# A change to a kernel

A Trainium2 kernel in raw Bass. Each change is traced through the code before it is run; then its result is given, and at the end why.

## The inputs

From the reference program:

~~~python
D_MODEL = 1024
BATCH = 1
SEQ = 256
DEPTH = 2
MEM_LEN = 256
MLA_HEADS = 8
MLA_NOPE_DIM = 64
MLA_ROPE_DIM = 32
MLA_V_DIM = 64
Q_LORA_RANK = 384
KV_LORA_RANK = 256
ROPE_THETA = 10000.0
DIL_HEADS = 8
DIL_HEAD_DIM = 64
DIL_PATTERNS = ((128, 1), (512, 4), (2048, 16))
N_BUCKETS = 32
MAX_DISTANCE = 2048
X_HEADS = 4
X_HEAD_DIM = D_MODEL // X_HEADS
D_FF = 4 * D_MODEL
Q_BLOCK = 128
EPS = 1e-6
MLA_WIDTH = MLA_HEADS * MLA_V_DIM
DIL_WIDTH = DIL_HEADS * DIL_HEAD_DIM
MIX_WIDTH = MLA_WIDTH + DIL_WIDTH
MLA_QK_DIM = MLA_NOPE_DIM + MLA_ROPE_DIM
IN_WIDTH = Q_LORA_RANK + KV_LORA_RANK + MLA_ROPE_DIM + 3 * DIL_WIDTH
DEPTH_2 = 1
D_MIX = D_MODEL
HEAD_DIM = 64
SG_WIDTH = D_MIX // 2
SG_GROUPS = SG_WIDTH // HEAD_DIM
SG_CHUNK = 128
NSA_WIDTH = D_MIX - SG_WIDTH
NSA_HEADS = NSA_WIDTH // HEAD_DIM
NSA_KV_HEADS = 2
NSA_GROUP = NSA_HEADS // NSA_KV_HEADS
KV_WIDTH = NSA_KV_HEADS * HEAD_DIM
N_BRANCH = 3
CMP_BLOCK = 32
CMP_STRIDE = 16
CMP_HIDDEN = 256
SLC_BLOCK = 64
def setup_inputs(seed=0):
    out = dict(first_inputs(seed))
    for name, value in second_inputs(seed + 1).items():
        if name != "x":
            out[name + "_2"] = value
    return out
def setup_inputs(seed=0):
    import zlib
    import numpy as np
    out = dict(_drawn_inputs(seed))
    spreads = {}
    factors = {'norm_mix_g_2': 2.695,
     'sg_ln_g_2': 8.0,
     'sg_ln_b_2': 8.0,
     'sg_b_2': 2.82,
     'q_norm_g_2': 8.0,
     'k_norm_g_2': 8.0,
     'cmp_b1_2': 8.0,
     'cmp_b2_2': 8.0,
     'mix_out_g_2': 3.217,
     'norm_mem_g_2': 8.0,
     'mem_kv_norm_g_2': 8.0,
     'mem_q_norm_g_2': 8.0,
     'mem_k_norm_g_2': 8.0,
     'norm_ffn_g_2': 7.173}
    for name, (base, spread) in spreads.items():
        noise = np.random.default_rng([zlib.crc32(name.encode()), seed]).standard_normal(out[name].shape)
        drawn = base * np.exp(spread * noise) if base else spread * noise
        out[name] = __import__('jax').numpy.asarray(drawn.astype(out[name].dtype))
    for name, factor in factors.items():
        out[name] = (out[name] * factor).astype(out[name].dtype)
    return out
~~~

## The kernel

This version passes the check below. Parts that the changes do not touch are left out, as marked.

~~~python
from contextlib import ExitStack
import numpy as np
import concourse.bass as bass
from concourse import mybir
F32 = mybir.dt.float32
F32R = mybir.dt.float32r
I32 = mybir.dt.int32
ALU = mybir.AluOpType
ACT = mybir.ActivationFunctionType
AX = mybir.AxisListType
P = 128
T = 256
TI = T // P
D = 1024
KD = D // P
EPS = 1e-6
DEPTH = 2
SLAB = 8 * 256
RAW = 2
RING = 3
P_RING, PT_RING = 4, 2
# ... lines 22 to 78 left out
N_CMP = 15
GELU_A, GELU_B = 0.044715, (2 / np.pi) ** 0.5
# ... lines 81 to 87 stand in the diff
    "c_lo": 5, "biased": 12, "neg_max": 16, "pt_v": 8, "o_evac": 8, "rinv": 8, "o_lo": 8,
    "x_part": 12, "x_new": 24, "up_scaled": 16, "h_lo": 16,
# ... lines 90 to 110 stand in the diff
     ("slab", 14), ("turn", 5), ("pv", 4), ("pv", 5)]
    + [("mem", b) for b in range(4)] + [("vturn", 0), ("cscores", 0), ("cscores", 1)]
    + [("scores", u) for u in range(6, 10)] + [("slab", 15), ("sgu", 0), ("sgu", 1), ("slab", 16), ("hs", 4), ("hs", 5),
# ... lines 114 to 123 stand in the diff
    if s < 5:
        return [(f"y{s}", "y_evac", s + 1)]
    if s in (5, 7):
        return [(f"ch{(s - 5) // 2}", "ch_evac", (s - 5) // 2 + 1)]
    if s in (6, 8):
        return []
    if s == 9:
        return [("kc", "kc_evac", 3)]
    if s == 10:
        return [("gates", "gate_exp", 1)]
    if s < 15:
        return [(f"g{s - 11}", "g_evac", s - 10)]
    if s < 17:
        return [(f"mk{s - 15}", "mk_evac", s - 14)]
    if s < 19:
        return [(f"mv{s - 17}", "mv_evac", s - 16)]
    if s < 23:
        return [(f"w{s - 19}", "w_evac", s - 18)]
    if s < 25:
        return [(f"mq{s - 23}", "mq_evac", s - 22)]
    if s < 27:
        return [(f"mo{b}", "w_evac", 5 + b) for b in (2 * (s - 25), 2 * (s - 25) + 1)]
    if s < 43:
        return [(f"up{s - 27}", "up_scaled", s - 26)]
    b, c = divmod(s - 43, 4)
    return [(f"down{b}", "w_evac", 9 + b)] if c == 0 else []
def bank_uses_2():
    uses = []
# ... lines 152 to 157 stand in the diff
            uses.append((f"turn{n}", *pt_signal(n)))
        elif kind == "pv":
            b, opens, _ = o_bank_2(n)
# ... lines 161 to 185 left out
def slab_banks(s):
    if s < 3:
        return [(f"z{s}", "z_evac", s + 1)]
    if s < 7:
        return [(f"z{s}", "z_evac", s + 2)]
    if s < 9:
        return [(f"z{s}", "v_evac", 2 * (s - 6))]
    if s < 11:
        return [(f"uq{b}", "z_evac", 9 + b) for b in (2 * (s - 9), 2 * (s - 9) + 1)]
    if s == 11:
        return [("uk0", "z_evac", 14), ("uk1", "z_evac", 16), ("uv0", "v_evac", 5), ("uv1", "v_evac", 6)]
    for first, name, signal, done in ((12, "xk", "xkv_evac", 1), (16, "xv", "xkv_evac", 5), (20, "mix", "a_evac", 1),
                                      (24, "xq", "z_evac", 17), (28, "xo", "a_evac", 5)):
        if s < first + 4:
            return [(f"{name}{s - first}", signal, done + s - first)]
    if s < 48:
        return [(f"up{s - 32}", "up_scaled", s - 31)]
    b, c = divmod(s - 48, 4)
    return [(f"down{b}", "a_evac", 9 + b)] if c == 0 else []
def bank_uses():
    uses = []
# ... lines 207 to 212 stand in the diff
            uses.append(("kpe", "kpe", 1))
        elif kind == "scores":
# ... lines 215 to 238 left out
def build(nc, A, out):
    ctx = ExitStack()
    with ctx:
        def sem(name):
            return ctx.enter_context(nc.semaphore(name))
        def sb(name, shape, dt=F32, on=ctx):
            return on.enter_context(nc.sbuf_tensor(name, shape, dt))
        raw = sb("raw", [P, RAW, SLAB])
        w_hi = sb("w_hi", [P, RING, SLAB], F32R)
        w_lo = sb("w_lo", [P, RING, SLAB], F32R)
        x_t = sb("x_t", [P, KD, T])
        act_hi = sb("act_hi", [P, KD, T], F32R)
        act_lo = sb("act_lo", [P, KD, T], F32R)
# ... lines 252 to 260 left out
        sumsq = sb("sumsq", [P, 2 * T])
        sq_next = sb("sq_next", [P, 2 * T])
# ... lines 263 to 269 left out
        qk_dil = sb("qk_dil", [P, KD, T])
# ... lines 271 to 273 left out
        with early:
# ... lines 275 to 279 left out
            o_hi = sb("o_hi", [P, KD, T], F32R, on=early)
            o_lo = sb("o_lo", [P, KD, T], F32R, on=early)
# ... lines 282 to 289 left out
        sig = {name: sem(name) for name in PER}
# ... lines 291 to 303 left out
        def value(name, layer, n):
            return layer * PER[name] + (n + (PER[name] if name in CREDIT else 0))
        ident = cst[:, C_IDENT:C_IDENT + P]
        sel = cst[:, C_SEL:C_SEL + P]
        ones = sb("ones", [P, P])
# ... lines 309 to 314 left out
        def slab_source(l, s):
            def cols(name, a, b, r0=0, r1=D):
# ... lines 317 to 341 left out
        def slab_source_2(s):
            def cols(name, a, b, r0=0, r1=D):
# ... lines 344 to 382 left out
        def split_views(s, dst, src):
# ... lines 384 to 390 left out
                return out
            (da, db), (ra, rb), pieces = slab_pieces(s)
# ... lines 393 to 407 stand in the diff
        def split_lo(dve, layer, s):
# ... lines 409 to 416 stand in the diff
        NU = len(USES)
        INDEX = {u[0]: n for n, u in enumerate(USES) if u}
        USES_2 = bank_uses_2()
        INDEX_2 = {u[0]: n for n, u in enumerate(USES_2)}
        def second(layer):
            return isinstance(layer, int) and layer == DEPTH
        def bank(use, layer=0):
            return banks[(INDEX_2 if second(layer) else INDEX)[use] % N_BANKS]
        def open_bank(pe, layer, use):
            n = (INDEX_2 if second(layer) else INDEX)[use] - N_BANKS
            if second(layer) and n >= 0:
                _, name, count = USES_2[n]
                if name in once:
                    pe.wait_ge(once[name], count)
                else:
                    pe.wait_ge(sig[name], value(name, DEPTH, count))
                return bank(use, layer)
            while USES[n % NU] is None:
                n -= N_BANKS
            _, name, count = USES[n % NU]
            pe.wait_ge(sig[name], value(name, layer, count - (PER[name] if n < 0 else 0)))
            return bank(use, layer)
        def products3(pe, o, stat_hi, stat_lo, mov_hi, mov_lo, first, last):
# ... lines 440 to 451 stand in the diff
                    if ready is not None and m == 0:
                        ready(k)
# ... lines 454 to 462 stand in the diff
                    ins = products3(pe, o[:, T * i:T * i + T], src_hi[:, k, t], src_lo[:, k, t],
                                    wh[:, k], wl[:, k], k == 0, k == 7)
            ins.then_inc(sig["slab_used"], 1)
# ... lines 466 to 479 left out
        def v2(name, n):
            return value(name, DEPTH, n)
# ... lines 482 to 508 left out
        def _(sp):
# ... lines 510 to 525 left out
            for s in range(59):
# ... lines 527 to 529 left out
                dst = raw[:, s % RAW, 0:n]
                if s in (3, 4):
                    dst = dst.rearrange("p (k v n) -> p k v n", k=8, v=2)
                    for v in range(2):
                        sp.dma_start(dst[:, :, v], src[:, :, v]).then_inc(raw_loaded[s % RAW], 16)
                else:
                    sp.dma_start(dst.rearrange("p (k n) -> p k n", k=src.shape[1]), src)\
                        .then_inc(raw_loaded[s % RAW], 16)
            for b in range(4):
                sp.wait_ge(once["out_evac"], b + 1)
                sp.dma_start(out[0, :, 256 * b:256 * b + 256].rearrange("(i p) n -> p i n", p=P), out_rows[:, b])\
                    .then_inc(out_stored, 16)
            sp.wait_ge(out_stored, 16 * 4)
        @block.gpsimd
        def _(pool):
            pool.memset(v_mla[:, 0, 0:P], 0.0).then_inc(i_clear, 1)
            pool.memset(small[0:33, 0:8], 1.0).then_inc(i_clear, 1)
            pool.memset(ones[:, :], 1.0).then_inc(i_clear, 1)
# ... lines 548 to 567 left out
            pool.wait_ge(i_load["skew"], 16)
# ... lines 569 to 575 stand in the diff
            with pool.Fori(0, DEPTH) as layer:
# ... lines 577 to 583 left out
            pool.wait_ge(sig["slab_used"], value("slab_used", DEPTH - 1, 64))
# ... lines 585 to 594 left out
            for n in range(4):
                if n < TI:
                    pool.wait_ge(once["b_part"], n + 1)
                    pool.wait_ge(sig["o_evac"], v2("o_evac", n + 1))
                else:
                    pool.wait_ge(sig["o_evac"], v2("o_evac", n + 1))
# ... lines 601 to 605 left out
        def _(act):
# ... lines 607 to 612 left out
            act.wait_ge(i_load["mem"], 16)
# ... lines 614 to 630 left out
            def scaled_hi(layer, first, src, dst, gain, n=8, src_ready=None, square=None, gains=g_cur):
                for k in range(n):
# ... lines 633 to 637 left out
                    if square is not None and k % 2:
# ... lines 639 to 645 stand in the diff
                act.wait_ge(sig["stat_mm"], value("stat_mm", layer, stat + 1))
                act.activation(root[:, 0:width], bank(use, layer)[:, 0:width], ACT.Sqrt, scale=1.0 / d, bias=eps)\
                    .then_inc(sig["root"], 1)
            def branch_out(layer, norm, first_slab, first, per_bank=1):
                name = {2: "mix", 4: "xo", 6: "down"}[norm]
                pos = {2: 1, 4: 3, 6: 5}[norm]
                for b in range(4):
# ... lines 653 to 656 left out
                    act.wait_ge(sig["slab_used"], value("slab_used", layer, s + per_bank))
# ... lines 658 to 670 left out
            def causal_exps(layer, u):
                i, heads, kt = (unit_2 if second(layer) else unit)(u % 6)
                exps(layer, u, len(heads), P * kt, 16 * (u // 6) + 8 * i + heads[0], step=heads.step)
# ... lines 674 to 680 left out
            def turned_out(layer, u):
                act.wait_ge(sig["p_turned"], value("p_turned", layer, u + 1))
                if u >= PT_RING:
                    act.wait_ge(sig["pv"], value("pv", layer, u - PT_RING + 1))
                act.activation(p_t[:, u % PT_RING, :], bank(f"turn{u}", layer)[:, :], ACT.Copy)\
                    .then_inc(sig["pt_a"], 1)
            def o_part(layer, b, tile0, i):
                act.wait_ge(sig["o_turned"], value("o_turned", layer, b + 1))
                act.activation(o_hi[:, tile0:tile0 + 4, P * i:P * i + P],
                               bank(f"ot{b}", layer)[:, :].rearrange("p (a t) -> p a t", a=4), ACT.Copy)\
                    .then_inc(sig["o_hi"], 1)
            with act.Fori(0, DEPTH) as layer:
# ... lines 693 to 711 left out
                act.activation(k_t[64:P, :, :], bank("kpe")[64:P, 0:T].unsqueeze(1).broadcast_to([64, HEADS, T]),
                               ACT.Copy).then_inc(sig["kpe"], 1)
                split_hi(act, layer, 9)
                for u in range(4):
                    causal_exps(layer, u)
                    if u in (1, 2):
                        b = u - 1
                        split_hi(act, layer, 10 + b)
                        act.wait_ge(sig["slab_used"], value("slab_used", layer, 8 + b))
# ... lines 721 to 731 stand in the diff
                split_hi(act, layer, 14)
# ... lines 733 to 737 left out
                for b in range(4):
                    causal_exps(layer, 6 + b)
# ... lines 740 to 753 stand in the diff
                        turned_out(layer, 9 + 2 * b)
# ... lines 755 to 779 left out
            def head_square(n, src, dst, ready, count):
                act.wait_ge(once[ready], count)
                if n >= 2:
                    act.wait_ge(once["hs_done"], n - 1)
                act.activation(dst(head_sq[:, n % 2, :]), src, ACT.Square).then_inc(once["hs_square"], 1)
# ... lines 785 to 794 left out
            def gelu_in(b):
                dst = (v_dil if b < 2 else vx)[:, :, 256 * (b % 2):256 * (b % 2) + 256]
# ... lines 797 to 971 left out
        def _(dve):
# ... lines 973 to 1030 left out
            def scaled(layer, use, dst, scale, slab=None, cols=None):
                if slab is not None:
                    dve.wait_ge(sig["slab_used"], value("slab_used", layer, slab + 1))
                b = bank(use)[:, :]
                dve.scalar_tensor_tensor(dst, halves(b), scale, twice(rstd[:, 0:T]), ALU.mult, ALU.mult)\
                    .then_inc(sig["z_evac"], 1)
            def bias_and_max(layer, u):
                i, heads, kt = (unit_2 if second(layer) else unit)(u % 6)
                n, w, step = len(heads), P * kt, heads.step
                dve.wait_ge(sig["scores"], value("scores", layer, u + 1))
                if u >= P_RING:
                    dve.wait_ge(sig["p_turned"], value("p_turned", layer, u - P_RING + 1))
                dst = probs[:, u % P_RING, :].rearrange("p (h k) -> p h k", k=w)
                if u < 6 and not second(layer):
                    table = toep[:, heads[0]:heads[0] + step * (n - 1) + 1:step, T - w:T]
                else:
                    table = causal[:, T - w:T].unsqueeze(1).broadcast_to([P, n, w])
                dve.tensor_tensor(dst, bank(f"scores{u}", layer)[:, :].rearrange("p (h k) -> p h k", k=w), table,
                                  ALU.add).then_inc(sig["biased"], 1)
                dve.wait_ge(sig["biased"], value("biased", layer, u + 1))
                c = 16 * (u // 6) + 8 * i + heads[0]
                dve.tensor_reduce(neg_max[:, c:c + step * (n - 1) + 1:step], dst, AX.X, ALU.max, negate=True)\
                    .then_inc(sig["neg_max"], 1)
            def turned_out(layer, u):
                dve.wait_ge(sig["p_turned"], value("p_turned", layer, u + 1))
                if u >= PT_RING:
                    dve.wait_ge(sig["pv"], value("pv", layer, u - PT_RING + 1))
                dve.tensor_copy(p_t[:, u % PT_RING, :], bank(f"turn{u}", layer)[:, :]).then_inc(sig["pt_v"], 1)
# ... lines 1059 to 1076 left out
            def residual(layer, stat, norm, a_first, gain, next_first, next_gain):
                inverse_root(layer, stat, rstd[:, 0:T], root[:, 0:T])
                for j in range(4):
                    dve.wait_ge(sig["a_evac"], value("a_evac", layer, a_first + j + 1))
                    pair = qk_dil[:, 2 * j:2 * j + 2, :]
# ... lines 1082 to 1092 left out
            def hidden_up(layer, used, split):
                for b in range(17):
                    if b < 16:
                        dve.wait_ge(sig["slab_used"], value("slab_used", layer, used + b))
# ... lines 1097 to 1107 left out
            with dve.Fori(0, DEPTH) as layer:
# ... lines 1109 to 1121 left out
                dve.wait_ge(sig["slab_used"], value("slab_used", layer, 4))
# ... lines 1123 to 1127 left out
                split_lo(dve, layer, 6)
                scaled(layer, "z4", qk_dil[:, 2:4, :], DIL_SCALE, 4)
# ... lines 1130 to 1141 stand in the diff
                split_lo(dve, layer, 9)
                for u in range(4):
# ... lines 1144 to 1149 stand in the diff
                def query_bank(b):
                    if b % 2 == 0:
                        dve.wait_ge(sig["first_bank"], value("first_bank", layer, b // 2 + 1))
                    else:
                        dve.wait_ge(sig["slab_used"], value("slab_used", layer, 10 + b // 2))
                    dve.tensor_tensor(q_t[:, 2 * b:2 * b + 2, :], halves(bank(f"uq{b}")[:, :]), twice(rope_q[:, :]),
# ... lines 1156 to 1163 stand in the diff
                query_bank(2)
                query_bank(3)
                split_lo(dve, layer, 13)
                turned_out(layer, 4)
                for b in range(2):
                    dve.wait_ge(sig["first_bank"], value("first_bank", layer, 3 + b))
                    for half in range(2):
                        src = halves(bank(f"uk{b}")[64 * half:64 * half + 64, :])
                        dst = k_t[0:64, 4 * b:4 * b + 4, :].rearrange("p (m a) t -> p m a t", a=2)[:, :, half, :]
                        dve.tensor_copy(dst, src).then_inc(sig["z_evac"], 1)
# ... lines 1174 to 1176 left out
                bias_and_max(layer, 7)
                split_lo(dve, layer, 15)
                bias_and_max(layer, 8)
                o_rest(layer, 0, 4, 0)
                o_rest(layer, 1, 4, 1)
                split_lo(dve, layer, 16)
                bias_and_max(layer, 9)
                split_lo(dve, layer, 17)
                split_lo(dve, layer, 18)
                turned_out(layer, 6)
                bias_and_max(layer, 10)
                bias_and_max(layer, 11)
# ... lines 1189 to 1205 left out
                for u in range(12, 16):
                    dve.wait_ge(sig["scores"], value("scores", layer, u + 1))
# ... lines 1208 to 1269 left out
            def gelu_poly(b):
                part = gelu_part[b % 2]
# ... lines 1272 to 1501 left out
            for n in range(2):
                pair = q_t[:, 2 * n:2 * n + 2, :]
# ... lines 1504 to 1532 left out
        def _(pe):
# ... lines 1534 to 1553 left out
            pe.wait_ge(i_load["gains_2"], 16 * sum(P // src.shape[1] for _, src in gain_rows_2(A)))
# ... lines 1555 to 1557 left out
            def stat(layer, n):
                b = open_bank(pe, layer, f"stat{n}")
                if n == 1:
# ... lines 1561 to 1564 left out
                                            start=k == k0, stop=k == k1 - 1)
                    ins.then_inc(sig["stat_mm"], 1)
# ... lines 1567 to 1580 stand in the diff
                if u < 12:
# ... lines 1582 to 1584 left out
                    if u == 6:
                        pe.wait_ge(sig["z_evac"], value("z_evac", layer, 16))
                        pe.wait_ge(sig["kpe"], value("kpe", layer, 1))
# ... lines 1588 to 1603 left out
                ins.then_inc(sig["scores"], 1)
            def turn(layer, u):
# ... lines 1606 to 1610 left out
            def pv(layer, u):
                n, opens, _ = o_bank(u)
# ... lines 1613 to 1631 left out
                ins.then_inc(sig["pv"], 1)
            def turn_o(layer, n):
# ... lines 1634 to 1637 left out
                ins.then_inc(sig["o_turned"], 1)
# ... lines 1639 to 1645 stand in the diff
                        if m % 2 == 0:
                            b = open_bank(pe, layer, names[m // 2])
# ... lines 1648 to 1654 stand in the diff
                    ins.then_inc(sig["slab_used"], 1)
# ... lines 1656 to 1663 stand in the diff
                        o = b[:, T * (m % 2):T * (m % 2) + T]
# ... lines 1665 to 1670 left out
                    for i in range(TI):
# ... lines 1672 to 1676 left out
                        ins.then_inc(sig["first_bank"] if i == 0 else sig["slab_used"], 1)
                elif s in (7, 8) or 16 <= s < 20:
# ... lines 1679 to 1695 stand in the diff
                    if n == 0:
                        pe.wait_ge(sig["h_lo"], value("h_lo", layer, 4 * c + 4))
# ... lines 1698 to 1704 stand in the diff
                        ins = pe.matmul(b[:, T * m:T * m + T], wh[:, k, cs], h_hi[:, 8 * c + k],
                                        start=c == 0 and k == 0 and m == 0, stop=False, skip_group_check=True)
                        pe.matmul(b[:, T * m:T * m + T], wh[:, k, cs], h_lo[:, 8 * c + k],
                                  start=False, stop=False, skip_group_check=True)
# ... lines 1709 to 1723 stand in the diff
            def stat_2(n):
                b = open_bank(pe, DEPTH, f"stat{n}")
                sum_tokens(DEPTH, b, n, n == 0)
            def head_sums(n):
# ... lines 1728 to 1732 left out
            def turn_token_weights(n):
# ... lines 1734 to 1738 left out
            def turn_memory(n):
# ... lines 1740 to 1802 left out
            def pv_2(u):
                n, opens, _ = o_bank_2(u)
                b = open_bank(pe, DEPTH, f"o{n}") if opens else bank(f"o{n}", DEPTH)
                name, count = pt_signal(u)
                pe.wait_ge(sig[name], v2(name, count))
# ... lines 1808 to 1822 left out
                ins.then_inc(sig["pv"], 1)
            def turn_o_2(n):
# ... lines 1825 to 1828 left out
                else:
                    pe.wait_ge(sig["o_evac"], v2("o_evac", n + 1))
# ... lines 1831 to 1841 left out
                ins.then_inc(once["out_turned"], 1)
# ... lines 1843 to 1852 stand in the diff
                    for i in range(TI):
# ... lines 1854 to 1857 left out
                    ins.then_inc(sig["slab_used"], 1)
                elif 5 <= s < 9:
                    kind, half = divmod(s - 5, 2)
# ... lines 1861 to 1867 stand in the diff
                        for k in range(8):
# ... lines 1869 to 1872 left out
                            ins = pe.matmul(o, wl[:, k, c], hi, start=False, stop=half == 1 and k == 7,
                                            skip_group_check=True)
                    ins.then_inc(sig["slab_used"], 1)
                elif s == 9:
# ... lines 1877 to 1884 stand in the diff
                            ins = products3(pe, b[:, 64 * kind:64 * kind + 30], wh[:, 2 * kind + k], wl[:, 2 * kind + k],
                                            ch_hi[:, c], ch_lo[:, c], k == 0, k == 1)
                    ins.then_inc(sig["slab_used"], 1)
# ... lines 1888 to 1895 stand in the diff
                            ins = products3(pe, b[:, 24 * i:24 * i + 24], act_hi[:, k, t], act_lo[:, k, t],
                                            wh[:, k], wl[:, k], k == 0, k == 7)
                    ins.then_inc(sig["slab_used"], 1)
# ... lines 1899 to 1905 stand in the diff
                        if m % 2 == 0:
                            b = open_bank(pe, DEPTH, names[m // 2])
                        c = slice(P * m, P * m + P)
                        for k in range(4):
                            ins = products3(pe, b[:, T * (m % 2):T * (m % 2) + T], wh[:, k, c], wl[:, k, c],
                                            o_hi[:, k], o_lo[:, k], k == 0, k == 3)
# ... lines 1912 to 1922 stand in the diff
                    columns_slab(pe, DEPTH, s, b, *(o_parts if 19 <= s < 23 else act_parts), ready=wait)
                else:
                    n, c = divmod(s - 43, 4)
                    b = open_bank(pe, DEPTH, names[0]) if c == 0 else bank(f"down{n}", DEPTH)
# ... lines 1927 to 1933 stand in the diff
            for kind, n in TE_ORDER_2:
# ... lines 1935 to 1949 left out
~~~

## The check

Each version is built for the chip and then run in the instruction-level simulator with its race detector on. The run must end, and the outputs must be finite and agree with the reference within bounds. A version can fail by a data race, a semaphore race, a deadlock, NaN or inf, wrong values, a read of memory that it has not written, or a refusal by the build. The simulator fills memory that was never written with NaN and refuses most reads of bytes that still belong to an earlier tile.

## Change 1, to the kernel above

~~~diff
--- before.py
+++ after.py
@@ -81,7 +81,7 @@
 PER = {
     "slab_used": 64, "stat_mm": 7, "kpe_mm": 1, "scores": 16, "p_turned": 16, "pv": 16, "o_turned": 8,
     "first_bank": 5,
-    "sumsq": 18,
+    "sumsq": 12,
     "slab_hi": 64, "act_hi": 32, "square": 24, "root": 7, "c_square": 1, "c_hi": 5, "kpe": 1,
     "v_evac": 6, "probs": 16, "pt_a": 8, "xkv_evac": 8, "o_hi": 8, "a_evac": 12, "h_sq": 16,
     "slab_lo": 64, "act_lo": 32, "rstd": 7, "gains": 1, "rope_k": 1, "z_evac": 20, "c_norm": 2,
@@ -90,21 +90,21 @@
 }
 CREDIT = ["slab_lo", "root", "a_evac", "up_scaled", "x_new"]
 TE_ORDER = (
-    [("slab", 0), ("stat", 0), ("slab", 1), ("slab", 2), ("slab", 3), ("slab", 4), ("slab", 5), ("stat", 1),
-     ("slab", 6), ("kpe", 0)] + [("scores", u) for u in range(4)] + [("slab", 7), ("slab", 8), ("slab", 9),
+    [("pair", 0), ("stat", 0), ("slab", 2), ("slab", 3), ("slab", 4), ("slab", 5), ("stat", 1),
+     ("slab", 6), ("kpe", 0), ("slab", 7)] + [("scores", u) for u in range(4)] + [("slab", 8), ("slab", 9),
      ("turn", 0), ("scores", 4), ("turn", 1), ("pv", 0), ("scores", 5), ("turn", 2), ("pv", 1), ("slab", 10),
      ("turn", 3), ("pv", 2), ("turn", 4), ("pv", 3), ("slab", 11), ("turn", 5), ("pv", 4), ("pv", 5)]
     + [("scores", u) for u in range(6, 10)] + [("slab", 12), ("ot", 0), ("ot", 1), ("slab", 13), ("slab", 14),
      ("slab", 15), ("turn", 6), ("scores", 10), ("turn", 7), ("pv", 6), ("scores", 11), ("turn", 8), ("pv", 7),
      ("slab", 16), ("turn", 9), ("pv", 8), ("turn", 10), ("pv", 9), ("slab", 17), ("turn", 11), ("pv", 10),
-     ("pv", 11), ("slab", 18), ("slab", 19), ("ot", 2), ("ot", 3)]
-    + [("slab", s) for s in range(20, 24)] + [("stat", 2), ("slab", 24), ("stat", 3), ("slab", 25), ("slab", 26),
+     ("pv", 11), ("slab", 18), ("ot", 2), ("ot", 3), ("slab", 19)]
+    + [("slab", s) for s in range(20, 24)] + [("stat", 2), ("pair", 24), ("stat", 3), ("slab", 26),
      ("slab", 27)] + [("scores", u) for u in range(12, 16)] + [("turn", 12), ("turn", 13), ("pv", 12),
      ("turn", 14), ("pv", 13), ("turn", 15), ("pv", 14), ("pv", 15)] + [("ot", b) for b in range(4, 8)]
-    + [("slab", s) for s in range(28, 32)] + [("stat", 4), ("slab", 32), ("stat", 5)]
-    + [("slab", s) for s in range(33, 64)] + [("stat", 6)])
+    + [("slab", s) for s in range(28, 32)] + [("stat", 4), ("pair", 32), ("stat", 5)]
+    + [("slab", s) for s in range(34, 64)] + [("stat", 6)])
 TE_ORDER_2 = (
-    [("slab", 0), ("stat", 0), ("slab", 1), ("slab", 2), ("slab", 3), ("slab", 4), ("hs", 0), ("sgw", 0), ("sgw", 1),
+    [("pair", 0), ("stat", 0), ("slab", 2), ("slab", 3), ("slab", 4), ("hs", 0), ("sgw", 0), ("sgw", 1),
      ("slab", 5), ("slab", 6), ("hs", 1), ("hs", 2), ("slab", 7), ("slab", 8), ("slab", 9), ("hs", 3), ("slab", 10)]
     + [("scores", u) for u in range(4)] + [("slab", 11), ("slab", 12), ("turn", 0), ("scores", 4), ("turn", 1),
      ("pv", 0), ("scores", 5), ("turn", 2), ("pv", 1), ("slab", 13), ("turn", 3), ("pv", 2), ("turn", 4), ("pv", 3),
@@ -114,10 +114,10 @@
      ("cturn", 0), ("cpv", 0), ("cpv", 1), ("turn", 6), ("scores", 10), ("turn", 7), ("pv", 6), ("scores", 11),
      ("turn", 8), ("pv", 7), ("slab", 17), ("turn", 9), ("pv", 8), ("turn", 10), ("pv", 9), ("turn", 11), ("pv", 10),
      ("pv", 11), ("slab", 18)] + [("ot", b) for b in range(4)]
-    + [("slab", s) for s in range(19, 24)] + [("stat", 1), ("slab", 24), ("hs", 6), ("hs", 7)]
+    + [("slab", s) for s in range(19, 23)] + [("pair", 23), ("stat", 1), ("hs", 6), ("hs", 7)]
     + [("scores", u) for u in range(12, 16)] + [("turn", 12), ("turn", 13), ("pv", 12), ("turn", 14), ("pv", 13),
      ("turn", 15), ("pv", 14), ("pv", 15)] + [("ot", 4), ("ot", 5)]
-    + [("slab", s) for s in range(25, 28)] + [("stat", 2)] + [("slab", s) for s in range(28, 51)]
+    + [("slab", 25), ("slab", 26), ("pair", 27), ("stat", 2)] + [("slab", s) for s in range(29, 51)]
     + [("out", 0)] + [("slab", s) for s in range(51, 55)] + [("out", 1)] + [("slab", s) for s in range(55, 59)]
     + [("out", 2), ("out", 3)])
 def slab_banks_2(s):
@@ -152,6 +152,8 @@
     for kind, n in TE_ORDER_2:
         if kind == "slab":
             uses += slab_banks_2(n)
+        elif kind == "pair":
+            uses += slab_banks_2(n) + slab_banks_2(n + 1)
         elif kind == "scores":
             uses.append((f"scores{n}", "biased" if n < 12 else "probs", n + 1))
         elif kind == "turn":
@@ -207,6 +209,8 @@
     for kind, n in TE_ORDER:
         if kind == "slab":
             uses += slab_banks(n)
+        elif kind == "pair":
+            uses += slab_banks(n) + slab_banks(n + 1)
         elif kind == "stat":
             uses.append((f"stat{n}", "root", n + 1))
         elif kind == "kpe":
@@ -393,15 +397,18 @@
             d = dst[:, 0:da * db].rearrange("p (a b) -> p a b", a=da)
             r = src[:, 0:ra * rb].rearrange("p (a b) -> p a b", a=ra)
             return [(d[:, :, x0:x1], r[:, :, y0:y1]) for (x0, x1), (y0, y1) in pieces]
-        def slot(s):
-            return (s if s < 64 else s - 64) % RING
+        def slot(layer, s):
+            if second(layer) or s < 16:
+                return s % RING
+            return (s + 2) % RING
         def split_hi(act, layer, s):
             loads = s // RAW + 1 + (second(layer) and s >= 3)
             act.wait_ge(raw_loaded[s % RAW], layer * (16 * 32) + 16 * loads)
             if s >= 3:
-                act.wait_ge(sig["slab_used"], value("slab_used", layer, {64: 64, 65: 62, 66: 63}.get(s, s - 2)))
+                last = s - 2 if second(layer) else {16: 16, 17: 14, 18: 15}.get(s, s - 2)
+                act.wait_ge(sig["slab_used"], value("slab_used", layer, last))
             pieces = split_views_2 if second(layer) else split_views
-            views = pieces(s if s < 64 else 0, w_hi[:, slot(s)], raw[:, s % RAW])
+            views = pieces(s if s < 64 else 0, w_hi[:, slot(layer, s)], raw[:, s % RAW])
             for n, (d, r) in enumerate(views):
                 ins = act.activation(d, r, ACT.Copy)
             ins.then_inc(sig["slab_hi"], 1)
@@ -409,8 +416,8 @@
             dve.wait_ge(sig["slab_hi"], value("slab_hi", layer, s + 1))
             sp = s if s < 64 else 0
             pieces = split_views_2 if second(layer) else split_views
-            for (d, r), (h, _) in zip(pieces(sp, w_lo[:, slot(s)], raw[:, s % RAW]),
-                                      pieces(sp, w_hi[:, slot(s)], raw[:, s % RAW])):
+            for (d, r), (h, _) in zip(pieces(sp, w_lo[:, slot(layer, s)], raw[:, s % RAW]),
+                                      pieces(sp, w_hi[:, slot(layer, s)], raw[:, s % RAW])):
                 ins = dve.tensor_tensor(d, r, h.bitcast(F32), ALU.subtract)
             ins.then_inc(sig["slab_lo"], 1)
         USES = bank_uses()
@@ -440,12 +447,12 @@
             pe.matmul(o, stat_hi, mov_hi, start=first, stop=False)
             pe.matmul(o, stat_hi, mov_lo, start=False, stop=False)
             return pe.matmul(o, stat_lo, mov_hi, start=False, stop=last)
-        def w_view(s, cols):
-            return (w_hi[:, slot(s)].rearrange("p (k n) -> p k n", n=cols),
-                    w_lo[:, slot(s)].rearrange("p (k n) -> p k n", n=cols))
+        def w_view(layer, s, cols):
+            return (w_hi[:, slot(layer, s)].rearrange("p (k n) -> p k n", n=cols),
+                    w_lo[:, slot(layer, s)].rearrange("p (k n) -> p k n", n=cols))
         def columns_slab(pe, layer, s, o, src_hi, src_lo, ready=None, first=True, last=True):
             pe.wait_ge(sig["slab_lo"], value("slab_lo", layer, s + 1))
-            wh, wl = w_view(s, 256)
+            wh, wl = w_view(layer, s, 256)
             for m in range(2):
                 c = slice(128 * m, 128 * m + 128)
                 for k in range(8):
@@ -454,9 +461,32 @@
                     ins = products3(pe, o[:, T * m:T * m + T], wh[:, k, c], wl[:, k, c],
                                     src_hi[:, k], src_lo[:, k], first and k == 0, last and k == 7)
             ins.then_inc(sig["slab_used"], 1)
+        def slab_pair(pe, layer, s, names, ready):
+            outs = [open_bank(pe, layer, name) for name in names]
+            for n in range(2):
+                pe.wait_ge(sig["slab_lo"], value("slab_lo", layer, s + n + 1))
+            for k in range(8):
+                pe.wait_ge(sig["act_lo"], value("act_lo", layer, ready + k + 1))
+                for n, o in enumerate(outs):
+                    wh, wl = w_view(layer, s + n, 256)
+                    if second(layer) and s + n == 1:
+                        tiles = [(o[:, 0:T], wh[:, k, 0:P], wl[:, k, 0:P], act_hi[:, k], act_lo[:, k])]
+                        for i in range(TI):
+                            t = slice(P * i, P * i + P)
+                            tiles.append((o[:, T + P * i:T + P * i + P], act_hi[:, k, t], act_lo[:, k, t],
+                                          wh[:, k, P:2 * P], wl[:, k, P:2 * P]))
+                    else:
+                        tiles = [(o[:, T * m:T * m + T], wh[:, k, P * m:P * m + P], wl[:, k, P * m:P * m + P],
+                                  act_hi[:, k], act_lo[:, k]) for m in range(2)]
+                    for m, (dst, stat_hi, stat_lo, mov_hi, mov_lo) in enumerate(tiles):
+                        pe.matmul(dst, stat_hi, mov_hi, start=k == 0 and m == 0, stop=False, skip_group_check=True)
+                        pe.matmul(dst, stat_hi, mov_lo, start=False, stop=False, skip_group_check=True)
+                        ins = pe.matmul(dst, stat_lo, mov_hi, start=False, stop=k == 7, skip_group_check=True)
+                    if k == 7:
+                        ins.then_inc(sig["slab_used"], 1)
         def rows_slab(pe, layer, s, o, src_hi, src_lo):
             pe.wait_ge(sig["slab_lo"], value("slab_lo", layer, s + 1))
-            wh, wl = w_view(s, 256)
+            wh, wl = w_view(layer, s, 256)
             for i in range(TI):
                 t = slice(P * i, P * i + P)
                 for k in range(8):
@@ -569,7 +599,7 @@
             pool.dma_start(toep[:, :, :], bass.AP(toep_skew.tensor, P - 1, [[511, P], [P * 512, HEADS], [1, T]]))\
                 .then_inc(i_load["toep"], 16)
             def add_squares(layer, norm):
-                for j in range(1, 4):
+                for j in range(1, 3):
                     pool.wait_ge(sig["square"], value("square", layer, 4 * norm + j + 1))
                     pool.tensor_tensor(sumsq[:, :], sumsq[:, :], sq_next[:, :], ALU.add)\
                         .then_inc(sig["sumsq"], 1)
@@ -639,7 +669,7 @@
                         squares(layer, square, k // 2, src[:, k - 1:k + 1])
             def squares(layer, norm, j, src):
                 if j >= 2:
-                    act.wait_ge(sig["sumsq"], value("sumsq", layer, 3 * norm + j - 1))
+                    act.wait_ge(sig["sumsq"], value("sumsq", layer, 2 * norm + j - 1))
                 act.activation(halves(sumsq[:, :] if j == 0 else sq_next[:, :]), src, ACT.Square)\
                     .then_inc(sig["square"], 1)
             def root_of(layer, stat, use, width, d=D):
@@ -721,11 +751,11 @@
                         for t in range(TI):
                             act.activation(v_dil[:, t, T * b:T * b + T], bank(f"z{7 + b}")[:, T * t:T * t + T],
                                            ACT.Copy, scale=rstd[:, T + t:T + t + 1]).then_inc(sig["v_evac"], 1)
+                causal_exps(layer, 4)
+                turned_out(layer, 1)
                 act.wait_ge(sig["slab_used"], value("slab_used", layer, 9))
                 scaled_hi(layer, 8, mem_t, act_hi, G_MEM)
                 split_hi(act, layer, 12)
-                causal_exps(layer, 4)
-                turned_out(layer, 1)
                 causal_exps(layer, 5)
                 split_hi(act, layer, 13)
                 turned_out(layer, 3)
@@ -740,14 +770,19 @@
                     if b == 1:
                         o_part(layer, 0, 4, 0)
                         o_part(layer, 1, 4, 1)
-                    split_hi(act, layer, 15 + b)
+                    if b == 0:
+                        split_hi(act, layer, 15)
+                    act.wait_ge(sig["slab_used"], value("slab_used", layer, 13 + b))
                     act.activation(kx_t[:, 2 * b:2 * b + 2, :], halves(bank(f"xk{b}")[:, :]), ACT.Copy)\
                         .then_inc(sig["xkv_evac"], 1)
+                for s in range(16, 19):
+                    split_hi(act, layer, s)
                 causal_exps(layer, 10)
                 turned_out(layer, 7)
                 causal_exps(layer, 11)
                 for b in range(4):
                     split_hi(act, layer, 19 + b)
+                    act.wait_ge(sig["slab_used"], value("slab_used", layer, 17 + b))
                     act.activation(vx[:, :, T * b:T * b + T], halves(bank(f"xv{b}")[:, :]), ACT.Copy)\
                         .then_inc(sig["xkv_evac"], 1)
                     if b < 2:
@@ -1130,12 +1165,12 @@
                 split_lo(dve, layer, 7)
                 scaled(layer, "z5", qk_dil[:, 4:6, :], 1.0, 5)
                 split_lo(dve, layer, 8)
+                scaled(layer, "z6", qk_dil[:, 6:8, :], 1.0, 6)
                 inverse_root(layer, 1, rstd_c[:, :, :], halves(root[:, :]))
                 for n, (a, b) in enumerate(((0, 3), (3, 5))):
                     dve.tensor_tensor(latents[:, a:b, :], latents[:, a:b, :],
                                       rstd_c[:, n, :].unsqueeze(1).broadcast_to([P, b - a, T]), ALU.mult)\
                         .then_inc(sig["c_norm"], 1)
-                scaled(layer, "z6", qk_dil[:, 6:8, :], 1.0, 6)
                 dve.wait_ge(sig["c_norm"], value("c_norm", layer, 2))
                 for k in range(5):
                     rest(layer, "c_lo", k + 1, latents, G_Q, o_hi, o_lo)
@@ -1144,6 +1179,8 @@
                     bias_and_max(layer, u)
                 split_lo(dve, layer, 10)
                 split_lo(dve, layer, 11)
+                turned_out(layer, 0)
+                bias_and_max(layer, 4)
                 for k in range(8):
                     rest(layer, "act_lo", 8 + k + 1, mem_t, G_MEM, act_hi, act_lo)
                 split_lo(dve, layer, 12)
@@ -1156,8 +1193,6 @@
                                       ALU.mult).then_inc(sig["z_evac"], 1)
                 query_bank(0)
                 query_bank(1)
-                turned_out(layer, 0)
-                bias_and_max(layer, 4)
                 bias_and_max(layer, 5)
                 turned_out(layer, 2)
                 o_out(layer, 0, 1, 0, 8)
@@ -1567,14 +1602,17 @@
                     return
                 sum_tokens(layer, b, n - (n > 1), n == 0)
             def sum_tokens(layer, b, norm, both):
-                pe.wait_ge(sig["sumsq"], value("sumsq", layer, 3 * norm + 3))
-                for a in range(2):
-                    ins = pe.matmul(b[:, 0:T], ones[:, :], sumsq[:, T * a:T * a + T], start=a == 0, stop=a == 1)
+                pe.wait_ge(sig["sumsq"], value("sumsq", layer, 2 * norm + 2))
+                parts = [(src, a) for src in (sumsq, sq_next) for a in range(2)]
+                for n, (src, a) in enumerate(parts):
+                    if n == 2:
+                        pe.wait_ge(sig["square"], value("square", layer, 4 * norm + 4))
+                    ins = pe.matmul(b[:, 0:T], ones[:, :], src[:, T * a:T * a + T], start=n == 0, stop=n == 3)
                 if both:
                     for i in range(TI):
-                        for a in range(2):
-                            ins = pe.matmul(b[:, T + i:T + i + 1], sumsq[:, T * a + P * i:T * a + P * i + P],
-                                            ones[:, 0:1], start=a == 0, stop=a == 1)
+                        for n, (src, a) in enumerate(parts):
+                            ins = pe.matmul(b[:, T + i:T + i + 1], src[:, T * a + P * i:T * a + P * i + P],
+                                            ones[:, 0:1], start=n == 0, stop=n == 3)
                 ins.then_inc(sig["stat_mm"], 1)
             def scores(layer, u):
                 b = open_bank(pe, layer, f"scores{u}")
@@ -1639,7 +1677,7 @@
             def slab(layer, s):
                 names = [u for u, _, _ in slab_banks(s)]
                 if s in (9, 10):
-                    wh, wl = w_view(s, 512)
+                    wh, wl = w_view(layer, s, 512)
                     pe.wait_ge(sig["slab_lo"], value("slab_lo", layer, s + 1))
                     pe.wait_ge(sig["c_lo"], value("c_lo", layer, 3))
                     for m in range(4):
@@ -1648,7 +1686,7 @@
                         o = b[:, T * (m % 2):T * (m % 2) + T]
                         for k in range(3):
                             c = slice(P * m, P * m + P)
-                            ins = products3(pe, o, wh3(s)[:, k, c], wl3(s)[:, k, c], o_hi[:, k], o_lo[:, k],
+                            ins = products3(pe, o, wh3(layer, s)[:, k, c], wl3(layer, s)[:, k, c], o_hi[:, k], o_lo[:, k],
                                             k == 0, k == 2)
                         if m == 1:
                             ins.then_inc(sig["first_bank"], 1)
@@ -1656,8 +1694,8 @@
                 elif s == 11:
                     pe.wait_ge(sig["slab_lo"], value("slab_lo", layer, s + 1))
                     pe.wait_ge(sig["c_lo"], value("c_lo", layer, 5))
-                    wh = w_hi[:, slot(s)].rearrange("p (a k n) -> p a k n", a=2, k=2)
-                    wl = w_lo[:, slot(s)].rearrange("p (a k n) -> p a k n", a=2, k=2)
+                    wh = w_hi[:, slot(layer, s)].rearrange("p (a k n) -> p a k n", a=2, k=2)
+                    wl = w_lo[:, slot(layer, s)].rearrange("p (a k n) -> p a k n", a=2, k=2)
                     for m in range(4):
                         if m % 2 == 0:
                             b = open_bank(pe, layer, names[m // 2])
@@ -1679,17 +1717,14 @@
                     rows_slab(pe, layer, s, open_bank(pe, layer, names[0]), act_hi, act_lo)
                 elif s < 48:
                     b = open_bank(pe, layer, names[0])
-                    part, src, ready = {0: (0, (act_hi, act_lo), 0), 12: (12, (act_hi, act_lo), 8),
-                                        20: (20, (o_hi, o_lo), None), 24: (24, (act_hi, act_lo), 16),
-                                        28: (28, (o_hi, o_lo), None), 32: (32, (act_hi, act_lo), 24)}[
-                        max(x for x in (0, 12, 20, 24, 28, 32) if x <= s)]
                     wait = None
-                    if s == part and ready is not None:
+                    if s == 12:
                         def wait(k):
-                            pe.wait_ge(sig["act_lo"], value("act_lo", layer, ready + k + 1))
-                    elif s == part:
+                            pe.wait_ge(sig["act_lo"], value("act_lo", layer, 8 + k + 1))
+                    elif s in (20, 28):
                         pe.wait_ge(sig["o_lo"], value("o_lo", layer, 4 if s == 20 else 8))
-                    columns_slab(pe, layer, s, b, *src, ready=wait)
+                    from_o = 20 <= s < 24 or 28 <= s < 32
+                    columns_slab(pe, layer, s, b, *((o_hi, o_lo) if from_o else (act_hi, act_lo)), ready=wait)
                 else:
                     n, c = divmod(s - 48, 4)
                     b = open_bank(pe, layer, names[0]) if c == 0 else bank(f"down{n}")
@@ -1698,7 +1733,7 @@
                     down_slab(layer, s, b, c)
             def down_slab(layer, s, b, c):
                 pe.wait_ge(sig["slab_lo"], value("slab_lo", layer, s + 1))
-                wh, wl = w_view(s, 256)
+                wh, wl = w_view(layer, s, 256)
                 for m in range(2):
                     cs = slice(P * m, P * m + P)
                     for k in range(8):
@@ -1709,15 +1744,18 @@
                         ins = pe.matmul(b[:, T * m:T * m + T], wl[:, k, cs], h_hi[:, 8 * c + k],
                                         start=False, stop=c == 3 and k == 7, skip_group_check=True)
                 ins.then_inc(sig["slab_used"], 1)
-            def wh3(s):
-                return w_hi[:, slot(s), 0:1536].rearrange("p (k n) -> p k n", k=3)
-            def wl3(s):
-                return w_lo[:, slot(s), 0:1536].rearrange("p (k n) -> p k n", k=3)
+            def wh3(layer, s):
+                return w_hi[:, slot(layer, s), 0:1536].rearrange("p (k n) -> p k n", k=3)
+            def wl3(layer, s):
+                return w_lo[:, slot(layer, s), 0:1536].rearrange("p (k n) -> p k n", k=3)
             def kpe(layer, _):
                 b = open_bank(pe, layer, "kpe")
                 pe.wait_ge(sig["z_evac"], value("z_evac", layer, 5))
                 pe.matmul(b[:, 0:T], sel, latents[:, 5, :], start=True, stop=True).then_inc(sig["kpe_mm"], 1)
-            steps = {"slab": slab, "stat": stat, "kpe": kpe, "scores": scores, "turn": turn, "pv": pv, "ot": turn_o}
+            def pair(layer, s):
+                names = [slab_banks(s + n)[0][0] for n in range(2)]
+                slab_pair(pe, layer, s, names, {0: 0, 24: 16, 32: 24}[s])
+            steps = {"slab": slab, "pair": pair, "stat": stat, "kpe": kpe, "scores": scores, "turn": turn, "pv": pv, "ot": turn_o}
             with pe.Fori(0, DEPTH) as layer:
                 for kind, n in TE_ORDER:
                     steps[kind](layer, n)
@@ -1843,10 +1881,10 @@
             def slab_2(s):
                 names = [u for u, _, _ in slab_banks_2(s)]
                 act_parts, o_parts = (act_hi, act_lo), (o_hi, o_lo)
-                if s in (1, 2):
+                if s == 2:
                     b = open_bank(pe, DEPTH, names[0])
                     pe.wait_ge(sig["slab_lo"], v2("slab_lo", s + 1))
-                    wh, wl = w_view(s, 256)
+                    wh, wl = w_view(DEPTH, s, 256)
                     for k in range(8):
                         products3(pe, b[:, 0:T], wh[:, k, 0:P], wl[:, k, 0:P], act_hi[:, k], act_lo[:, k],
                                   k == 0, k == 7)
@@ -1861,7 +1899,7 @@
                     b = open_bank(pe, DEPTH, names[0]) if half == 0 else bank(f"ch{kind}", DEPTH)
                     pe.wait_ge(sig["slab_lo"], v2("slab_lo", s + 1))
                     pe.wait_ge(once["cin_lo"], 1)
-                    wh, wl = w_view(s, 256)
+                    wh, wl = w_view(DEPTH, s, 256)
                     for m in range(2):
                         c = slice(P * m, P * m + P)
                         o = b[:, 30 * m:30 * m + 30]
@@ -1877,8 +1915,8 @@
                     b = open_bank(pe, DEPTH, names[0])
                     pe.wait_ge(sig["slab_lo"], v2("slab_lo", s + 1))
                     pe.wait_ge(once["ch_lo"], 2)
-                    wh = w_hi[:, slot(s), 0:512].rearrange("p (k n) -> p k n", n=P)
-                    wl = w_lo[:, slot(s), 0:512].rearrange("p (k n) -> p k n", n=P)
+                    wh = w_hi[:, slot(DEPTH, s), 0:512].rearrange("p (k n) -> p k n", n=P)
+                    wl = w_lo[:, slot(DEPTH, s), 0:512].rearrange("p (k n) -> p k n", n=P)
                     for kind in range(2):
                         for k in range(2):
                             c = slice(60 * kind + 30 * k, 60 * kind + 30 * k + 30)
@@ -1888,8 +1926,8 @@
                 elif s == 10:
                     b = open_bank(pe, DEPTH, names[0])
                     pe.wait_ge(sig["slab_lo"], v2("slab_lo", s + 1))
-                    wh = w_hi[:, slot(s), 0:192].rearrange("p (k n) -> p k n", n=24)
-                    wl = w_lo[:, slot(s), 0:192].rearrange("p (k n) -> p k n", n=24)
+                    wh = w_hi[:, slot(DEPTH, s), 0:192].rearrange("p (k n) -> p k n", n=24)
+                    wl = w_lo[:, slot(DEPTH, s), 0:192].rearrange("p (k n) -> p k n", n=24)
                     for i in range(TI):
                         t = slice(P * i, P * i + P)
                         for k in range(8):
@@ -1899,7 +1937,7 @@
                 elif 11 <= s < 15 or 17 <= s < 19:
                     rows_slab(pe, DEPTH, s, open_bank(pe, DEPTH, names[0]), *act_parts)
                 elif s in (25, 26):
-                    wh, wl = w_view(s, 512)
+                    wh, wl = w_view(DEPTH, s, 512)
                     pe.wait_ge(sig["slab_lo"], v2("slab_lo", s + 1))
                     pe.wait_ge(sig["o_lo"], v2("o_lo", 6))
                     for m in range(4):
@@ -1912,11 +1950,10 @@
                         if m % 2:
                             ins.then_inc(sig["first_bank" if m == 1 else "slab_used"], 1)
                 elif s < 43:
-                    ready = {0: 0, 15: 8, 23: 16, 27: 24}.get(s)
                     wait = None
-                    if ready is not None:
+                    if s == 15:
                         def wait(k):
-                            pe.wait_ge(sig["act_lo"], v2("act_lo", ready + k + 1))
+                            pe.wait_ge(sig["act_lo"], v2("act_lo", 8 + k + 1))
                     b = open_bank(pe, DEPTH, names[0])
                     if s == 19:
                         pe.wait_ge(sig["o_lo"], v2("o_lo", 4))
@@ -1927,7 +1964,10 @@
                     if n == 0:
                         pe.wait_ge(sig["h_lo"], v2("h_lo", 4 * c + 4))
                     down_slab(DEPTH, s, b, c)
-            steps_2 = {"slab": slab_2, "stat": stat_2, "hs": head_sums, "sgw": turn_token_weights, "mem": turn_memory,
+            def pair_2(s):
+                names = [slab_banks_2(s + n)[0][0] for n in range(2)]
+                slab_pair(pe, DEPTH, s, names, {0: 0, 23: 16, 27: 24}[s])
+            steps_2 = {"slab": slab_2, "pair": pair_2, "stat": stat_2, "hs": head_sums, "sgw": turn_token_weights, "mem": turn_memory,
                        "vturn": turn_compressed_values, "cscores": compressed_scores, "cturn": turn_compressed,
                        "cpv": compressed_pv, "sgu": spatial, "scores": scores_2, "pv": pv_2, "ot": turn_o_2,
                        "turn": lambda u: turn(DEPTH, u), "out": turn_out}
~~~

### Trace

1. The diff, hunk by hunk.
 - `PER["sumsq"]` 18 to 12.
 - `TE_ORDER`: pairs 0, 24, 32; slab 7 before scores 0 to 3; ot 2 and 3 before slab 19. `TE_ORDER_2`: pairs 0, 23, 27.
 - Both bank-use lists: "pair" adds the uses of s and s+1.
 - `slot(layer, s)`: ring slot shifted from slab 16 on; the `split_hi` wait table changes; `split_lo` uses the new slots.
 - `w_view` takes a layer; new `slab_pair` on `act_hi`, `act_lo`, two PSUM banks.
 - Pool `add_squares` j = 1, 2; ACT `squares` wait 2·norm.
 - ACT: causal_exps 4 and turned_out 1 move up; splits 16 to 18 leave the `b` loop; explicit `slab_used` waits appear.
 - DVE: z6 scaling, turned_out 0 and bias_and_max 4 move up.
 - PE `sum_tokens` reads `sumsq` and `sq_next`; slab functions take a layer; pair steps are registered.

2. Squares. Pool now waits `square` 4·norm+2 and +3 and signals `sumsq` twice: six norms give 12, matching `PER`. ACT at j=2 waits 2·norm+1, at j=3 waits 2·norm+2, so square 3 overwrites `sq_next` only after the second add. PE waits `sumsq` 2·norm+2 and, before n == 2, `square` 4·norm+4. Could the next norm's j=0 or j=1 overwrite operands PE still reads? `root_of` on ACT waits `stat_mm` for that norm, and ACT issues it before the next norm's squares, so later squares follow it. The sum is over the same four pieces. This closes on the `stat_mm` wait.

3. Slots in the layer loop. Slabs 13, 14, 15 lie in slots 1, 2, 0. Slab 16 gets 18 % 3 = 0, slab 17 gets 1, slab 18 gets 2. Slab 16 must follow slab 15: wait 16. Slab 17 must follow 13: wait 14. Slab 18 must follow 14: wait 15. The table `{16: 16, 17: 14, 18: 15}` gives exactly these. Slab 19 is slot 0, last held by 16, and needs 17 = s-2.

4. Layer end. Slab 63 gets 65 % 3 = 2. Slabs 64, 65, 66 get slots 0, 1, 2, which the next layer reads as slabs 0, 1, 2 with `s % RING`. Slab 64 waits 62, and slot 0 was last held by 61, used at count 62. Slab 65 waits 63 (slab 62), slab 66 waits 64 (slab 63). The second part uses s % 3 throughout, agreeing with 64 to 66. No slot is overwritten early.

5. `slab_pair`. For k = 0, m = 0 the first matmul carries start=True, clearing the bank's bits; m = 1 then finds them clear and overwrites, which the Trainium skill's PSUM page gives as a legal idiom for groups on disjoint columns. For slab 1 of the second part, tiles 1 and 2 use columns T to T+128 and T+128 to T+256, disjoint too. The final `slab_used` increments are in order n = 0, 1. The banks are opened in list order s, s+1, as in the use lists. Does any engine need slab s used before it splits s+1? The splitting lines around slabs 0, 24 and 32 are left out, so this remains undecided.

6. ACT's memory-key loop. After the change ACT runs, for b = 0 to 3: `causal_exps(layer, 6 + b)`, o_part at b = 1, `split_hi(act, layer, 15)` at b = 0 only, then `act.wait_ge(sig["slab_used"], value("slab_used", layer, 13 + b))` and the `kx_t` copy. Does that wait replace the one lost with the split? The old split 15+b waited count 13+b, meaning slab 12+b was used, and the explicit wait has the same count. The bank read is therefore ordered.

7. What else did the moved splits supply? Formerly slab 16 was split at b = 1, after causal_exps 7; slab 17 at b = 2; slab 18 at b = 3. Now `for s in range(16, 19)` stands at the indentation of `for b in range(4):`, so slab 16 is split only after causal_exps(6), (7), (8), (9) and all four copies.

8. DVE in this stretch is untouched and printed: `bias_and_max(layer, 7)`, `split_lo(dve, layer, 15)`, `bias_and_max(layer, 8)`, two `o_rest`, `split_lo(dve, layer, 16)`, `bias_and_max(layer, 9)`. `split_lo` begins with `dve.wait_ge(sig["slab_hi"], value("slab_hi", layer, s + 1))`: for s = 16, layer 0, count 17.

9. Counts at that moment. ACT has split slabs 0 to 15, so `slab_hi` is 16. Count 17 comes from `split_hi(act, layer, 16)`, behind b = 3. At b = 3 ACT calls `causal_exps(layer, 9)`, which passes column c = 16·(9//6)+8·i+heads[0], the column where `bias_and_max(layer, 9)` writes `neg_max`, and exponentiates the biased scores of unit 9. The body of `exps` is left out, but it consumes `probs` slot 9 % 4 = 1 and that `neg_max` column, for which `neg_max` count 10 is the signal. Only `bias_and_max(layer, 9)` raises it to 10, and DVE issues that after `split_lo` 16.

10. Is there another path out? `slab_hi` is incremented only in `split_hi`, on ACT; slab 16 has no other split. DVE's queue is strict FIFO by the Trainium skill's TensorE page, and a wait holds its instruction stream, so bias_and_max 9 cannot pass the split. ACT is likewise in order. Hence DVE waits for `slab_hi` 17, ACT for `neg_max` 10, and each increment lies behind the other's wait. In the old order slab 16 was split at b = 1, needing only units 6 and 7; no cycle arose.

11. Could the earlier part of the stretch stop first? At b = 0 slab 15 is split and waits `slab_used` 13 (slab 12). DVE `split_lo` 15 follows bias 7, and ACT's b = 1 needs unit 7, available. `o_rest` 0 and 1 need o_part at b = 1, before any need of unit 9. PE reaches slab 15 with split 15 ready. So ACT runs through b = 2 and stalls at b = 3; the kx copy for b = 2 waits count 15, slab 14, reachable.

12. The other moves. ACT takes causal_exps 4 and turned_out 1 before the memory scaling, and DVE takes turned_out 0 and bias_and_max 4 before its act_lo remainders. PE has turn 0, scores 4, turn 1 before slab 10, and slab 9 before those, so `slab_used` 9 is not blocked by them. z6 before the latent normalisation needs slab 6 used, which PE issues after stat 1 (whose root ACT supplies); no wait on c_norm stands before it. No cycle shows here in the printed lines.

13. Ranking. The slot renaming, square sums and pair matmuls hold where printed. The cycle between `split_lo` 16 with `bias_and_max` 9 on DVE and `causal_exps` 9 with `split_hi` 16 on ACT is independent of timing and occurs already in layer 0. The only unseen link is the wait inside `exps`, required to order its reads of unit 9. The forecast is a deadlock.

Verdict before the run: it deadlocks (chance of passing: 4 in 100).

### Result

The version deadlocked.

~~~text
DeadlockException: Deadlock detected!
simulate(): machine quiescent with 19 timeline(s) still parked — deadlock:
  Core 0: DVE waits for ACT, ACT waits for DVE.
  The program has branches, so an instruction said to be still to come may never run.
  Core 0: DVE is stuck at I-2658 (TensorTensor, kernel.py:421): slab_hi (Sem109) is 16 and must be >= 17. ACT I-856 (Activation, kernel.py:413) adds 1 on each pass of its loop, and ACT is stuck in that loop at I-1073; 119 more instructions would add to it.
  Core 0: ACT is stuck at I-1073 (Activation, kernel.py:699): neg_max (Sem132) is 9 and must be >= 10. DVE I-2482 (TensorReduce, kernel.py:1087) adds 1 on each 
~~~

## Trying a fix

Steps 8 to 10 found this cycle: DVE's `slab_hi` wait (16, needs 17) is `split_lo` 16, and ACT's `neg_max` wait (9, needs 10) is `causal_exps` 9. DVE must issue `bias_and_max` 9 first; this keeps ACT's moved splits.

~~~diff
--- before.py
+++ after.py
@@ -1215,6 +1215,6 @@
                 o_rest(layer, 0, 4, 0)
                 o_rest(layer, 1, 4, 1)
+                bias_and_max(layer, 9)
                 split_lo(dve, layer, 16)
-                bias_and_max(layer, 9)
                 split_lo(dve, layer, 17)
                 split_lo(dve, layer, 18)
~~~

Unit 9 needs scores 9 and turn 5, both ahead of slab 12 on PE, so DVE raises `neg_max` to 10 and ACT reaches splits 16 to 18. These precede `causal_exps` 10 just as the three `split_lo` calls precede `bias_and_max` 10. The semaphore counts stay. The main risk is a hidden second fault: slab 19 now follows ot 2 and 3, and the DVE lines there are left out. That leaves a pass likelier than not. Chance of passing: 72 in 100.

The patched version passed the check.

The run confirms that the one exchanged pair of DVE lines lets the whole kernel end with outputs within bounds; the patched version was not run on a chip. The patch cures the fault, adds no wait and keeps every part of the change. It gives up the subtraction for slab 16 ahead of unit 9's bias on DVE. Splitting slab 16 on ACT before `causal_exps` 9 is another place to mend; no run tested it.

## Why change 1 failed

An engine's stream stops at a wait, so an increment queued behind it must not be one that another engine needs before it can make the increment that ends this wait. The rule comes from the code's waits and from the message. Before the change, `split_hi(act, layer, 15 + b)` split slab 16 at b = 1, behind units 6 and 7 and ahead of units 8 and 9. A chip would hang as well (not run): the Trainium skill's page on debugging hangs names unsatisfiable semaphore waits as a cause.

The trace in hindsight. The forecast was right, and for the real cause. Steps 7 to 10 decided it, and they hold: the late split of slab 16, the count that DVE lacks, and the count that ACT lacks. A target of 10 with 16 increments of `neg_max` a layer places the stall in the first layer, as step 13 says.

Step 9 inferred the wait in `exps`, whose body is left out; the message confirms it. Step 5 left open whether the splitting lines fit the paired slabs, and step 2 leaned on the partly unseen order of squares after the root. The patched version keeps both, and the moves of step 12, and passes, so the simulator finds no fault there. The trace named no second fault, and none showed.

To carry over. When a change moves a signalling step later on an in-order engine, or a wait earlier, list the waits that the signal now stands behind, and check whether what satisfies one of them is issued, directly or through further engines, only after a wait for that signal.
